# A change to a kernel

A Trainium2 kernel in raw Bass. Each change is traced through the code before it is run; then its result is given, and at the end why.

## The inputs

From the reference program:

~~~python
D_MODEL = 1024
BATCH = 1
SEQ = 256
DEPTH = 2
MEM_LEN = 256
HEAD_DIM = 64
ROPE_THETA = 10000.0
NORM_EPS = 1e-6
BLOCK = 128
SWA_HEADS = 8
SWA_KV_HEADS = 2
SWA_WINDOW = 128
MLA_HEADS = 8
MLA_Q_RANK = 384
MLA_KV_RANK = 256
MLA_NOPE_DIM = 64
MLA_ROPE_DIM = 32
MLA_V_DIM = 64
A_Q = SWA_HEADS * HEAD_DIM
A_KV = SWA_KV_HEADS * HEAD_DIM
EVEN_IN = A_Q + 2 * A_KV + MLA_Q_RANK + MLA_KV_RANK + MLA_ROPE_DIM
EVEN_SPLITS = [A_Q, A_Q + A_KV, A_Q + 2 * A_KV, A_Q + 2 * A_KV + MLA_Q_RANK,
               A_Q + 2 * A_KV + MLA_Q_RANK + MLA_KV_RANK]
EVEN_OUT = SWA_HEADS * HEAD_DIM + MLA_HEADS * MLA_V_DIM
DIL_HEADS = D_MODEL // HEAD_DIM
DIL_PATTERNS = ((128, 1), (512, 4), (2048, 16))
X_HEADS = 4
X_HEAD_DIM = 128
FFN_HIDDEN = -(-8 * D_MODEL // (3 * 256)) * 256
GRID_W = 64
CTX_LEN = 256
EPS = 1e-6
POOL_WINDOWS = (2, 4, 8, 16)
POOL_GROUPS = 4
POOL_GROUP_DIM = D_MODEL // 16
POOL_WIDTH = POOL_GROUPS * POOL_GROUP_DIM
SGU_CHUNK = 128
SGU_HEADS = 4
NA_KH = 8
def setup_inputs(seed=0):
    out = dict(first_inputs(seed))
    for name, value in second_inputs(seed + 1).items():
        if name != "x":
            out[name + "_2"] = value
    return out
def setup_inputs(seed=0):
    import zlib
    import numpy as np
    out = dict(_drawn_inputs(seed))
    spreads = {}
    factors = {'l0_mix_norm': 8.0,
     'l0_sinks': 7.463,
     'l0_q_norm': 8.0,
     'l0_kv_norm': 8.0,
     'l0_x_norm': 8.0,
     'l0_mem_norm': 8.0,
     'l0_ffn_norm': 6.231,
     'l1_mix_norm': 8.0,
     'l1_x_norm': 8.0,
     'l1_mem_norm': 8.0,
     'l1_ffn_norm': 6.571,
     'ctx_2': 21.48,
     'pool_scale_2': 2.708,
     'na_rpb_2': 7.528,
     'c_ctx_2': 8.0}
    for name, (base, spread) in spreads.items():
        noise = np.random.default_rng([zlib.crc32(name.encode()), seed]).standard_normal(out[name].shape)
        drawn = base * np.exp(spread * noise) if base else spread * noise
        out[name] = jnp.asarray(drawn.astype(out[name].dtype))
    for name, factor in factors.items():
        out[name] = (out[name] * factor).astype(out[name].dtype)
    return out
~~~

## The kernel

This version passes the check below. Parts that the changes do not touch are left out, as marked.

~~~python
from contextlib import ExitStack
import numpy as np
import concourse.bass as bass
from concourse import mybir
F32 = mybir.dt.float32
F32R = mybir.dt.float32r
I32 = mybir.dt.int32
ACT = mybir.ActivationFunctionType
ALU = mybir.AluOpType
AX = mybir.AxisListType
P = 128
D = 1024
KD = D // P
S = 256
# ... lines 15 to 108 left out
def build(nc, A, out):
    vcol = vec_columns()
    ctx = ExitStack()
    with ctx:
# ... lines 113 to 121 left out
        WL = sb("w_low", [P, NSPLIT, SLOT], F32R)
# ... lines 123 to 146 left out
        SKEW = nc.dram_tensor("skew", [2, 120, 64, 127], F32, kind="Internal").ap()
        def const(name, rows=P):
            lo, hi = CONST_COLS[name]
            return CST[0:rows, lo:hi]
        ident, ones = const("ident"), const("ones")
        row_of_two = [bass.AP(tensor=ident.tensor, offset=ident.offset + e, ap=[[ident.ap[0][0], 2], [0, 64]])
                      for e in range(2)]
        def view(t, base, shape, p0=0, p1=P):
            n = 1
            for x in t.shape[1:]:
                n *= x
            dims, step = [], 1
            for k in reversed(shape):
                dims.insert(0, [step, k])
                step *= k
            assert base + step <= n
            return bass.AP(tensor=t[:].tensor, offset=p0 * n + base, ap=[[n, p1 - p0]] + dims)
        TMP = view(PT, 2 * BANK, (2, BANK))
        OTHER = [view(PT, BANK * i, (2, S)) for i in range(2)]
        def wk(base, *shape, **kw):
            return view(WK, base, shape, **kw)
        class Pair:
            def __init__(self, high, low):
                self.high, self.low = high, low
            def tokens(self, lo, hi):
                return Pair(self.high[:, :, lo:hi], self.low[:, :, lo:hi])
            def tiles(self, lo, hi):
                return Pair(self.high[:, lo:hi, :], self.low[:, lo:hi, :])
        class Rows:
            def __init__(self, first, rest, n):
                self.first, self.rest, self.n = first, rest, n
            def __getitem__(self, at):
                p, k, c = at
                return self.first[p, k, c] if k < self.n else self.rest[p, k, c]
        def merged(T):
            n = 2048 // T
            a = hr(2048, n, T)
            return Pair(Rows(a.high, AT[:, 0], n), Rows(a.low, AT[:, 1], n))
        def hr(base, tiles, T):
            return Pair(view(HR, base, (tiles, T)), view(HR, 4096 + base, (tiles, T)))
        at_pair = Pair(AT[:, 0], AT[:, 1])
        nat = [wk(2048 * i, NB, D) for i in range(3)]
        raw_vec = wk(6144, 2, P)
        memt = view(BIAS, 2048, (KD, S))
        memn = view(BIAS, 0, (KD, S))
        q_t = lambda tiles, T: wk(0, tiles, T)
        k_t = lambda tiles, T: wk(2048, tiles, T)
        swa_k = wk(1024, 2, S)
        va = wk(1536, NB, P)
        kr = wk(1792, 1, S, p0=64, p1=96)
        kr_turned = wk(3328, 1, S, p0=64, p1=96)
        cq = wk(2048, 3, S)
        ckv = wk(2816, 2, S)
        sq_cq, sq_ckv = wk(3328, 3, S), view(BIAS, 2048, (2, S))
        mv = wk(2048, NB, 512)
        mq = wk(4352, MLA_H, S)
        mk = view(BIAS, 2048, (MLA_H, S))
        v_dil = wk(4096, NB, D)
        v_x = wk(3072, NB, 512)
        v_na = wk(4096, 2 * NB, 512)
        sq1 = wk(4352, KD, S)
        sq_x = view(BIAS, 0, (KD, S))
        sq2 = wk(0, KD, 2 * S)
        sq_ctx, sq_row = wk(0, KD, S), wk(1024, KD, S)
        sq_last = view(SM, 0, (KD, S))
        sq_half = (wk(0, KD, S), sq_last)
        pn = wk(0, 4, S)
        u_t = lambda T: wk(1024, 2, T)
        vs = wk(2048, 4, S)
        pool_a = wk(3072, NB, 4, S)
        po = wk(5120, 2, 2 * S)
        y_t = lambda T: wk(0, KD, T)
        out_nat, out_gain = wk(0, NB, D), wk(2048, D)
        OUT_T = ((PSS[0], PSO), (PSS[1], PST))
        lines = wk(0, 2, 127, p1=120)
        def vectors(q):
            return 2 if q < 4 else 1
        def mod_sum(q, s):
            if q == 0:
                return wk((4 + s) * D, D)
            if q == 1:
                return view(MASK, 0, (D,)) if s else view(ROPE, 0, (D,))
            return wk(D * (q - 2), D) if s else (view(ROPE, 0, (D,)) if q % 2 == 0 else wk(2 * D, D))
        sgu_b = PT[0:2, 0, 0, 0:S]
        sgu_rows = bass.AP(tensor=sgu_b.tensor, offset=sgu_b.offset,
                           ap=[list(sgu_b.ap[0]), [P, 2], [0, NB], [1, P]])
        sgu_t = view(MASK, 0, (4, P))
        raw_sgu = view(MASK, 512, (4, P))
        wpool = view(MASK, 1024, (2, P))
        ot = hr(0, 8, S)
        cqn, ckvn = hr(2048, 3, S), hr(2816, 2, S)
        ot_na = lambda T: hr(0, 4, T)
        pot = lambda T: hr(2048, 2, T)
        sot = lambda T: hr(3072, 2, T)
        hidden = lambda c, T: hr(2048 * (c % 2), 2048 // T, T)
        order = []
        def kp(w):
            return w.rearrange("(k p) n -> p k n", p=P)
        def part(src, base, n, at=0):
            return (base, n, at, src)
        def unit(*parts, words=SLOT, split=True):
            order.append((split, words, parts))
        def full(w, cols=256):
            kt = w.shape[0] // P
            for c in range(0, w.shape[1], cols):
                unit(part(kp(w)[:, :, c:c + cols], 0, cols), words=kt * cols)
        mod_units = [(0, c) for c in range(0, 4 * D, 256)]
        mod_used, ahead = [], []
        def modulation(n):
            for l, c in mod_units[len(mod_used):len(mod_used) + n]:
                unit(part(kp(A["w_mod_2"][l])[:, :, c:c + 256], 0, 256), split=False)
                mod_used.append(1)
        MODS = 8
        late_mods, EARLY = [], 16
        def beside(l, t):
            return l == 0 and 4 <= t < 4 + EARLY
        def late_modulation():
            at = len(late_mods)
            if at < EARLY + 16:
                q, j, n = at // 8, at % 8, 1
            else:
                q, j, n = 4 + (at - EARLY - 16) // 4, 2 * ((at - EARLY - 16) % 4), 2
            l, c = (0, q + 4) if q < 2 else (1, q - 2)
            unit(part(kp(A["w_mod_2"][l])[:, j:j + n, D * c:D * c + D], 0, D), words=n * D, split=False)
# ... lines 271 to 280 left out
        w = kp(A["l0_w_in"])
# ... lines 282 to 288 left out
        unit(part(kp(A["l0_w_uq"])[:, :, 0:576], 0, 576), words=3 * 576)
        unit(part(kp(A["l0_w_uq"])[:, :, 576:768], 0, 192), words=3 * 192)
        unit(part(kp(A["l0_w_ukv"]), 0, 1024))
        for l in range(2):
            n = f"l{l}_"
            if l:
                full(A["l1_w_qkv"])
            modulation(MODS)
            full(A[n + "w_out"])
            w = kp(A[n + "w_xkv"])
            for c in (0, 256, 512):
                unit(part(w[:, :, c:c + 256], 0, 256))
            full(A[n + "w_xq"])
            unit(part(w[:, :, 768:1024], 0, 256))
            full(A[n + "w_xo"], 512)
            for kind, c in ffn_turns:
                first, tiles = FFN_CHUNKS[c]
                if kind == "in":
                    for m in range(first, first + tiles, 2):
                        for name in ("w_gate", "w_up"):
                            unit(part(kp(A[n + name])[:, :, P * m:P * m + 256], 0, 256))
                else:
                    for m in range(0, D, 256):
                        unit(part(kp(A[n + "w_down"])[:, first:first + tiles, m:m + 256], 0, 256), words=tiles * 256)
        BR = (("w_pool_out_2", 2), ("w_sgu_out_2", 2), ("w_attn_out_2", 4))
        for l in range(2):
            T = 2 * S if l == 0 else S
            w = kp(A["w_in_2"][l])
# ... lines 317 to 320 left out
            for b, (name, kt) in enumerate(BR):
                for m in range(0, D, P):
                    unit(part(w[:, :, 2304 + b * D + m:2304 + b * D + m + P], 0, P),
                         part(kp(A[name][l])[:, :, m:m + P], 8 * P, P), words=(8 + kt) * P)
                    if beside(l, KD * b + m // P):
                        late_modulation()
            full(A["w_o_2"][l])
            tiles = 2048 // T
            for kind, c in ffn2_turns(T):
                if kind == "in":
                    for m in range(P * tiles * c, P * tiles * (c + 1), 256):
                        unit(part(kp(A["w_ff1_2"][l])[:, :, m:m + 256], 0, 256))
                        if l == 0:
                            late_modulation()
                else:
                    cols = SLOT // tiles
                    for m in range(0, D, cols):
                        unit(part(kp(A["w_ff2_2"][l])[:, tiles * c:tiles * (c + 1), m:m + cols], 0, cols))
# ... lines 339 to 366 left out
        pieces, raw_at, landed, after, arrivals = {}, {}, {}, {}, []
# ... lines 368 to 382 left out
        split_pieces = []
        for u in split_ids:
            split_pieces.append((split_pieces[-1] if split_pieces else 0) + len(pieces[u]))
# ... lines 386 to 446 left out
        w_low = sem("w_low_done")
# ... lines 448 to 481 left out
        skew_w = sem("skew_w")
# ... lines 483 to 487 left out
        pad_zero = sem("pad_zero")
# ... lines 489 to 495 left out
        ffn_split, bias_split, tables_free = [], [], []
# ... lines 497 to 543 left out
        def _(pe):
# ... lines 545 to 550 left out
            def take(kt, n, base=0):
# ... lines 552 to 555 left out
                pe.wait_ge(w_low, split_pieces[s])
# ... lines 557 to 920 left out
            for l in range(2):
# ... lines 922 to 1012 left out
                ffn_split.append(st["split"])
# ... lines 1014 to 1016 left out
                for kind, c in ffn_turns:
# ... lines 1018 to 1029 left out
                    else:
                        need(done[c])
                        if l and (kind, c) == ffn_turns[-2]:
                            mean_square(sq_ctx, KD, S)
# ... lines 1034 to 1039 left out
            for l in range(2):
                T = 2 * S if l == 0 else S
                blocks = list(range(T // P))
                if l == 0:
# ... lines 1044 to 1046 left out
                    mean_square(sq_row, KD, S)
# ... lines 1048 to 1144 left out
                        if l == 0 and t in early_rows:
                            late_rows(early_rows.index(t))
                        if l == 0 and t - 1 in early_rows:
                            late_columns(early_rows.index(t - 1))
                base = st["store"]
                st["store"] += KD
                if l:
                    side_by_side(4, merged(T), ready=lambda k: base + k + 1)
                else:
                    project(4, merged(T), T, ready=lambda k: base + k + 1)
                mean_square(sq2 if T == 2 * S else sq1, KD, T, busy=5)
                keep_busy(12 if T == 2 * S else 8, PSO)
                spread(T)
                keep_busy(24 if T == 2 * S else 14, PSO)
                ready = by_tile(T)
                tiles = 2048 // T
                done = {}
                if l == 0:
                    tables_free.append(st["split"] + 8)
                pe.wait_ge(max_done, st["task"])
                def step():
                    if l == 0:
                        assert not order[st["unit"]][0]
                        st["unit"] += 1
                        st["steps"] += 1
                        late_step(st["steps"])
                for kind, c in ffn2_turns(T):
                    if kind == "in":
                        for m in range(tiles // 2):
                            if l:
                                side_by_side(1, at_pair, ready=ready)
                            else:
                                project(1, at_pair, T, ready=ready)
                            ready = None
                            step()
                        st["store"] += tiles * T // BANK
                        done[c] = st["store"]
                    else:
                        need(done[c])
                        cols = SLOT // tiles
                        last = l == 1 and (kind, c) == ffn2_turns(T)[-1]
                        if l == 0 and (kind, c) == ffn2_turns(T)[-1]:
                            last_product(hidden(c, T), step)
                            continue
                        for m in range(D // cols):
                            if l:
                                side_by_side(1, hidden(c, T), kt=tiles)
                            else:
                                project(1, hidden(c, T), T, m=cols // P, kt=tiles)
                            step()
                            if last and m:
                                turn_out(m - 1, st["acc"] - 3)
                        if last:
                            turn_out(3, st["acc"] - 1)
            assert st["unit"] == len(order)
        @block.gpsimd
        def _(pool):
            st = {"phase": 0, "rot": 0, "task": 0, "acc": 0, "swaps": 0}
# ... lines 1203 to 1219 stand in the diff
                for g, r in zip(rotated[name] if name else raw, raw):
                    if name:
                        pool.wait_ge(acc_full, g + 1)
                    else:
                        n = st["swaps"]
                        st["swaps"] += 1
                        pool.wait_ge(exchanged[n % 2], 64 * (n // 2 + 1))
                    nc.gpsimd.tensor_tensor(r, r, cosv(r), ALU.mult).then_inc(rot_done, 1)
                    st["rot"] += 1
                    pool.wait_ge(rot_done, st["rot"])
            def attention(tasks, lead=None):
                slots, first = prob_slots(tasks), st["task"]
                for n, t in enumerate(tasks):
                    if n == 2 and lead is not None:
                        lead()
                    pool.wait_ge(inv_done, first + n + 1)
                    p = slots[n % len(slots)][:, 0:t["first"]]
# ... lines 1237 to 1244 stand in the diff
                                      ap=[[126, 64], [15 * 64 * 127, NA_H], [1, 64]])
                        dst = BIAS[64 * (r % 2):64 * (r % 2) + 64, r // 2, :, 64 * i:64 * i + 64]
                        pool.dma_start(dst, src).then_inc(bias_in, 16)
                pool.wait_ge(bias_in, 16 * 16 * (l + 1))
                win = const("window")
                for i in range(NB * NA_H):
                    pool.wait_ge(w_low, split_pieces[bias_split[l] + i])
                    row = BIAS[:, i // NA_H, i % NA_H, :]
                    nc.gpsimd.tensor_tensor(row, row, win, ALU.add).then_inc(bias_done, 1)
            pool.wait_ge(sin_done, 1)
# ... lines 1255 to 1261 stand in the diff
            pool.wait_ge(o_full, st["task"])
            for l in range(2):
                if l:
# ... lines 1265 to 1270 stand in the diff
        def _(act):
            st = {"phase": 0, "chain": 0, "acc": 0, "task": 0, "sig": 0, "split": 0, "store": 0, "res": [], "lot": 0,
                  "pair": 0, "roots": 0, "swaps": 0, "steps": EARLY}
            go = lambda: fence(act, st)
            for done, src, dst in (
                    (ident_in, A["consts"][:, 0:P], CST[:, 0:P]),
                    (first_in, A["vec_a"], raw_vec[0:117, 0, :]), (first_in, A["vec_b"], raw_vec[0:116, 1, :]),
                    (first_in, A["consts"][:, P:NFIRST], CST[:, P:NFIRST]),
                    (const_in, bass.AP(tensor=A["positions"].tensor, offset=0, ap=[[0, P], [1, S]]),
                     SM[:, 2, 0:S].bitcast(I32)),
                    (const_in, A["consts"][:, NFIRST:NCONST], CST[:, NFIRST:NCONST])):
                act.dma_start(dst, src).then_inc(done, 16)
            def bank():
                g = st["acc"]
                st["acc"] += 1
                act.wait_ge(acc_full, g + 1)
                return PSACC[g % 4], acc_free[g % 4]
            def split_piece(s, n):
                u = split_ids[s]
                w0, nw, _ = pieces[u][n]
                act.wait_ge(w_full[landed[u, n][0]], landed[u, n][1])
                r = raw_at[u, n]
                nc.scalar.activation(WH[:, s % NSPLIT, w0:w0 + nw], RAW[:, r:r + nw], ACT.Copy).then_inc(w_high, 1)
            def split(n=1):
                for _ in range(n):
                    s = st["split"]
                    if s >= len(split_ids):
                        return
                    st["split"] += 1
                    u = split_ids[s]
                    if s >= NSPLIT:
                        act.wait_ge(*split_free[s - NSPLIT])
                    for n in range(len(pieces[u])):
                        split_piece(s, n)
            def copy_out(dst, src=lambda b: b[:, 0:BANK], scale=1.0):
                b, free = bank()
                nc.scalar.activation(dst, src(b), ACT.Copy, scale=scale).then_inc(free, 1)
            def second_halves(dst):
                for j in range(2):
                    b, free = bank()
                    nc.scalar.activation(dst[:, S * j:S * j + S], b[:, S:2 * S], ACT.Copy).then_inc(relu_done, 1)
            def exchange(raw, g):
                n = st["swaps"]
                st["swaps"] += 1
                act.wait_ge(acc_free[g % 4], g // 4 + 1)
                if n > 1:
                    act.wait_ge(rope_done, 16 + n - 1)
                dst = OTHER[n % 2]
                for lo in range(4):
                    to = slice(64 * (lo // 2) + lo % 2, 64 * (lo // 2) + 64, 2)
                    of = slice(64 * (lo // 2) + (lo % 2 ^ 1), 64 * (lo // 2) + 64, 2)
                    act.dma_start(dst[to], raw[of]).then_inc(exchanged[n % 2], 16)
            def residual(n):
                st["res"] = list(range(st["acc"], st["acc"] + n))
                st["acc"] += n
            def squares(src, sq, nt, T, res=False):
                nc.scalar.activation(SCRATCH[:, st["roots"] % 11:st["roots"] % 11 + 1], EPSC[:], ACT.Sqrt)
# ... lines 1328 to 1473 left out
            act.wait_ge(pad_zero, 2)
# ... lines 1475 to 1485 left out
            for l in range(2):
# ... lines 1487 to 1567 left out
                first = 2 * st["res"]
                residual(6)
                split(3)
                st["res"] = first + st["res"]
                squares(XC, sq1, KD, S, res=True)
                copy_out(k_t(4, S)[:, 0:2, :], shape2)
                split()
                root(KD, S)
                todo = norm_chunks(S)
                highs(todo[0:3])
                copy_out(k_t(4, S)[:, 2:4, :], shape2)
                split()
                highs(todo[3:5])
                def vx_lead(i):
                    copy_out(v_x[:, :, S * i:S * i + S], shape2)
                    split()
                vx_lead(0)
                for i in range(2):
                    copy_out(q_t(4, S)[:, 2 * i:2 * i + 2, :], shape2, 128 ** -0.5)
                    split()
                attention(x_tasks, lead=lambda: vx_lead(1))
                gained_highs(2, vcol[f"l{l}_ffn_norm"])
                split()
                for kind, c in ffn_turns:
                    tiles = FFN_CHUNKS[c][1]
                    if kind == "in":
                        for m in range(0, tiles, 2):
                            i = st["sig"] % 2
                            second_halves(SM[:, i, :])
                            if m == c == 0:
                                root(KD, S)
                                split()
                            split()
                            st["sig"] += 1
                            act.wait_ge(gate_scaled, st["sig"])
                            nc.scalar.activation(SM[:, i, :], SM[:, i, :], ACT.Silu).then_inc(gated, 1)
                            act.wait_ge(stored, st["store"] - 1)
                            second_halves(TMP[:, st["store"] % 2, :])
                            if m or c:
                                split()
                            highs([hidden(c, S).tiles(m, m + 2)])
                    elif (kind, c) == ffn_turns[-1]:
                        act.wait_ge(gain_done, 3)
                        if l:
                            residual_squares(4, sq_row, S, gain=ROOTED)
                        else:
                            gained_highs(4, vcol["l1_mix_norm"], n=8)
                    elif l and (kind, c) == ffn_turns[-2]:
                        nc.scalar.activation(SCRATCH[:, st["roots"] % 11:st["roots"] % 11 + 1], EPSC[:], ACT.Sqrt)
                        st["roots"] += 1
                        root(KD, S, at=S)
                        st["acc"] += 4
                        split(2)
                        for i in range(2):
                            shifted_highs(0, 0, S, mem_chunks()[i:i + 1], 1, 2 * i)
                            split()
                        shifted_highs(0, 0, S, mem_chunks()[2:4], 1, 4)
                    elif l and (kind, c) == ffn_turns[2]:
# ... lines 1626 to 1631 stand in the diff
                        st["acc"] += 8
                        split(4)
            split()
            for l in range(2):
                T = 2 * S if l == 0 else S
                if l == 0:
                    copy_out(pn[:, 2:4, :], shape2)
                    root(KD, S, bias=EPS2)
                    shifted_highs(0, 0, S)
                    copy_out(vs[:, 2:4, :], shape2)
                    for k in range(KD):
                        nc.scalar.activation(sq_last[:, k, :], XC[:, k, 0:S], ACT.Square).then_inc(sq_done, 1)
                copy_out(pn[:, 0:2, :], shape2)
                split()
                copy_out(vs[:, 0:2, :], shape2)
                split()
                if l == 0:
                    root(KD, S, at=P)
                copy_out(sgu_t, shape(4))
                nb = T // P
                act.wait_ge(bn_done, 4 if l == 0 else 6)
                nc.scalar.activation(BN[:, 0:nb, 8], BN[:, 0:nb, 7], ACT.Sqrt, bias=EPSC[:]).then_inc(ln_root, 1)
                for m in banks(2, T):
                    copy_out(u_t(T)[:, m[0]:m[-1] + 1, :], shape(len(m)))
                if l:
                    root(KD, S, at=S)
                split()
                for s in range(T // S):
                    copy_out(po[:, :, S * s:S * s + S], shape2)
                for s in range(T // S):
                    g = st["acc"]
                    st["acc"] += 1
                    highs([pot(T).tokens(S * s, S * s + S)], ready=(acc_free[g % 4], g // 4 + 1))
                if l:
                    shifted_highs(1, 0, S, mem_chunks()[0:2], 1, 0)
                for s in range(T // S):
                    g = st["acc"]
                    st["acc"] += 1
                    highs([sot(T).tokens(S * s, S * s + S)], ready=(acc_free[g % 4], g // 4 + 1))
                if l:
                    shifted_highs(1, 0, S, mem_chunks()[2:4], 1, 4)
                for i in range(2):
                    for m in banks(2, T):
                        copy_out(q_t(4, T)[:, 2 * i + m[0]:2 * i + m[-1] + 1, :], shape(len(m)), 64 ** -0.5)
                    split()
                    exchange(na_raw(T)[i], st["acc"] - 1)
                for i in range(2):
                    for m in range(2):
                        copy_out(k_t(4, 2 * S)[:, 2 * i + m, :])
                    split()
                    exchange(na_raw(T)[2 + i], st["acc"] - 1)
                def na_lead(i):
                    for j in range(2):
                        copy_out(v_na[:, 2 * j:2 * j + 2, S * i:S * i + S], shape2)
                    split()
                na_lead(0)
                attention(na_tasks(l), lead=lambda: na_lead(1))
                for b3 in range(3):
                    for m in range(KD):
                        if l == 0 and KD * b3 + m - 1 in early_rows:
                            late_copy(early_rows.index(KD * b3 + m - 1))
                        b, free = bank()
                        i = st["sig"]
                        if b3 or m >= 2:
                            g = st["acc"] - 1 - 3
                            act.wait_ge(acc_free[g % 4], g // 4 + 1)
                        nc.scalar.activation(SM[:, i % 2, 0:T], b[:, 0:T], ACT.Sigmoid).then_inc(free, 1)
                        st["sig"] += 1
                        st["acc"] += 1
                        if b3 == 2:
                            for k in merge_turns(T)[m]:
                                merged_high(T, k)
                        split()
# ... lines 1705 to 1780 left out
        def _(dve):
# ... lines 1782 to 1798 left out
            def split_piece(s, n):
                u = split_ids[s]
                w0, nw, _ = pieces[u][n]
                done = split_pieces[s] - len(pieces[u]) + n + 1
                dve.wait_ge(w_high, done)
                r, c = raw_at[u, n], slice(w0, w0 + nw)
                V.tensor_tensor(WL[:, s % NSPLIT, c], RAW[:, r:r + nw], WH[:, s % NSPLIT, c].bitcast(F32),
                                ALU.subtract).then_inc(w_low, 1)
                raw_free[u, n] = (w_low, done)
# ... lines 1808 to 2169 left out
                    link(V.scalar_tensor_tensor(ang, turns, -c, ang, ALU.mult, ALU.add))
                if i % 2:
                    link(V.tensor_scalar(ang, ang, float(np.pi / 2), None, ALU.add))
                link(V.tensor_scalar(ang, ang, 3.1415925, -3.1415925, ALU.min, ALU.max))
                if i == 3:
                    V.tensor_copy(STAT[:, 0, 0:1], ROPE[:, 0, 0:1]).then_inc(angles, 1)
            for k in range(KD):
                g = st["acc"] + k // 2
                dve.wait_ge(acc_free[g % 4], g // 4 + 1)
                V.tensor_tensor(sq_x[:, k, :], XC[:, k, 0:S], XC[:, k, 0:S], ALU.mult).then_inc(sq_done, 1)
            st["acc"] += 5
            for l in range(2):
                if l == 0:
                    inverted(S)
                    split_piece(0, 0)
                    spreaded()
                    norm_tiles(XC, norm_chunks(S), S, vcol["l0_mix_norm"], lead=lambda: split_piece(0, 1))
                    st["split"] += 1
                    split()
                    angle(0)
                    split()
                    angle(1)
                    split()
                    st["acc"] += 6
                    plain_norm(memt, memn, at=S)
                    split()
                    memory(0, 0, 2)
                    angle(2)
                    angle(3)
                    split()
                    memory(0, 2, 4)
                    split()
                    dve.wait_ge(masks_in, 32)
                    V.tensor_scalar(SINK[:, 1, :], SINK[:, 0, :], -1.0, None, ALU.mult)
                    st["acc"] += 8
                    rstd(S)
                    gain_tiles(cq, chunks(cqn, 3, S), S, vcol["l0_q_norm"])
                    split()
                    flush()
                    st["acc"] += 1
                    dve.wait_ge(sin_done, 1)
                    rope(swa_raw[0:1], sin64)
                    split()
                    rope(swa_raw[1:3], sin64)
                    st["acc"] += 2
                    rstd(S, S)
                    gain_tiles(ckv, chunks(ckvn, 2, S), S, vcol["l0_kv_norm"], at=S)
                    flush()
                    st["acc"] += 2 + 4
                    split()
                    attention(swa_tasks + mla_tasks, MODS,
                              lead=lambda: rope(mla_raw[0:4], sin_mla),
                              between=(key_turned, key_spread))
                    st["acc"] += 2
                else:
                    g = st["acc"]
                    st["acc"] += 1
                    split()
# ... lines 2228 to 2234 stand in the diff
                            times_row(dil_raw[i], st["acc"], 64 ** -0.5 if i < 4 else 1.0)
                        st["acc"] += 1
                        split()
                        if i > 1:
                            rope(dil_raw[i - 2:i - 1], sin64)
                        if 2 <= i < 6:
                            memory(1, i - 2, i - 1)
                    attention(dil_tasks, MODS)
                    st["acc"] += 2
                for m in banks(8, S):
                    if m[0]:
                        residual_sums(m, None)
                    else:
                        residual_bank(m, None, S)
                    split()
                st["acc"] += 1
                split()
                norm(XC, norm_chunks(S), S, vcol[f"l{l}_x_norm"], halfway=split)
                split(2)
                attention(x_tasks, both=True)
                st["acc"] += 3 + 2
                gain = vcol[f"l{l}_ffn_norm"]
                for m in banks(8, S):
                    residual_bank(m, None, S)
                    if m[0]:
                        gained_low([m[0] - 2, m[0] - 1], gain)
                    if m[0] == 2:
                        split()
                gained_low([KD - 2, KD - 1], gain)
                split()
                for kind, c in ffn_turns:
                    tiles = FFN_CHUNKS[c][1]
                    if kind == "in":
                        for m in range(0, tiles, 2):
                            raw_gate = SM[:, st["sig"] % 2, :]
                            gate = raw_gate.rearrange("p (a n) -> p a n", a=2)
                            st["sig"] += 1
                            first_halves(raw_gate)
                            if m == c == 0:
                                inverted(S)
                                split()
                                rooted_row()
                            V.tensor_tensor(gate, gate, RROW2, ALU.mult).then_inc(gate_scaled, 1)
                            split()
                            dve.wait_ge(gated, st["sig"])
                            link(V.tensor_tensor(gate, gate, RROW2, ALU.mult))
                            i = room()
                            d = hidden(c, S).tiles(m, m + 2)
                            up = TMP[:, i % 2, :]
                            first_halves(up)
                            V.tensor_tensor(up, raw_gate, up, ALU.mult).then_inc(val_done, 1)
                            pending.append((i, d, None))
                            if m or c:
                                split()
                            flush()
                    else:
                        early = l == 1 and (kind, c) == ffn_turns[-2]
# ... lines 2292 to 2448 left out
                                st["sig"] += 1
                                late_op()
                                pending.append((i, hidden(c, T).tiles(m + n[0], m + n[-1] + 1), None))
                                flush()
                            split()
                    else:
                        if l == 0 and (kind, c) == ffn2_turns(T)[-1]:
                            mod_gain(1, 0)
                        nu = D * tiles // SLOT
                        nbk = 8 * T // BANK
                        last = l == 1 and (kind, c) == ffn2_turns(T)[-1]
                        if l == 0 and (kind, c) == ffn2_turns(T)[-1]:
                            singles = single_chunks()
                            for i in range(4):
                                residual_half(2 * i, 48 * l + 40, 0)
                                late_op()
                            late_known(6)
                            residual_half(0, 48 * l + 40, 1)
                            inverted(S)
                            spreaded()
                            mod_tiles(1, 0, singles[0:2], S, hold=True)
                            residual_half(2, 48 * l + 40, 1)
                            mod_tiles(1, 0, singles[2:3], S, k=2, hold=True)
                            split()
                            mod_tiles(1, 0, singles[3:8], S, k=3)
                            split()
                            residual_half(4, 48 * l + 40, 1)
                            late_known(7)
                            residual_half(6, 48 * l + 40, 1)
                            continue
                        for i in range(nu):
                            for m in banks(8, T)[i * nbk // nu:(i + 1) * nbk // nu]:
                                if l:
                                    residual_sums(m, 48 * l + 40)
                                else:
                                    residual_bank(m, 48 * l + 40, T)
                                    if m[0] % 2 == 0:
                                        late_op()
                            if i < nu - 1 or (kind, c) != ffn2_turns(T)[-1]:
                                split()
                            if last and i:
                                final_tiles(i - 1)
                        if last:
                            final_tiles(3)
            dve.wait_ge(fin_sq, 8)
            V.tensor_reduce(RCOL, STAT[:, 0:2, 0:4], AX.X, ALU.add).then_inc(fin_root, 1)
            dve.wait_ge(fin_root, 2)
            V.reciprocal(RCOL, RCOL).then_inc(fin_root, 1)
            dve.wait_ge(fin_root, 3)
            for j in range(2):
                y = out_nat[:, 0, BANK * j:BANK * j + BANK]
                if j == 0:
                    dve.wait_ge(fin_y, 8)
                V.tensor_scalar(y, y, RCOL[:, 0:1], None, ALU.mult).then_inc(fin_half, 1)
            assert st["split"] == len(split_ids)
        @block.sync
        def _(sp):
            def rows(name):
# ... lines 2507 to 2513 stand in the diff
                    sp.dma_start(wpool[lo:lo + 64, g // 2, lo:lo + 64], A["w_pool_2"][l, g]).then_inc(b2_in, 16)
                sp.dma_start(sgu_b.rearrange("e (i p) -> e i p", i=2),
                             A["sgu_b_2"][l].rearrange("(i e) p -> e i p", e=2)).then_inc(b2_in, 16)
                sp.dma_start(pool_a, A["pool_m"].rearrange("p (b g t) -> p b g t", b=NB, g=4)).then_inc(b2_in, 16)
            sp.dma_start(nat[0], rows("x")).then_inc(x_in, 16)
            for at, i in enumerate(landing):
                for l in range(2):
                    if i == split_ids[tables_free[l] + 6]:
                        small_tables(l)
                if at == NSPLIT:
                    sp.dma_start(nat[1], rows("mem")).then_inc(mem_in, 16)
                    sp.dma_start(nat[2], rows("ctx_2")).then_inc(ctx_in, 16)
                    sp.dma_start(MASK[:], A["masks"]).then_inc(masks_in, 16)
                    sp.dma_start(SINK[:, 0, :], bass.AP(tensor=A["l0_sinks"].tensor, offset=0, ap=[[0, P], [1, SWA_H]]))\
                        .then_inc(masks_in, 16)
                for n, (_, words, parts) in enumerate(pieces[i]):
                    last = {}
                    for p in after[i, n]:
                        done, value = raw_free[p]
                        last[done] = max(last.get(done, 0), value)
                    for done, value in last.items():
                        sp.wait_ge(done, value)
                    r, full = raw_at[i, n], w_full[landed[i, n][0]]
                    for width, col, src in parts:
                        piece = RAW[:, r:r + words].rearrange("p (k n) -> p k n", n=width)
                        sp.dma_start(piece[:, :, col:col + src.shape[2]], src).then_inc(full, 16)
            first = [r for v, r in VEC_A]
            row = sum(first[:[v for v, r in VEC_A].index("final_g_2")])
            sp.dma_start(out_gain, bass.AP(tensor=A["vec_a"].tensor, offset=row * P, ap=[[0, P], [1, D]]))\
                .then_inc(gain_in, 16)
            for j in range(2):
                sp.wait_ge(fin_half, j + 1)
                sp.dma_start(out[0, 0:P, BANK * j:BANK * j + BANK], out_nat[:, 0, BANK * j:BANK * j + BANK])\
                    .then_inc(out_sem2, 16)
            sp.wait_ge(out_sem2, 32)
_DIRECT = ["x", "mem", "positions", "l0_w_in", "l0_sinks", "l0_w_uq", "l0_w_ukv", "l0_w_out", "l0_w_xq", "l0_w_xkv",
           "l0_w_xo", "l0_w_gate", "l0_w_up", "l0_w_down", "l1_w_qkv", "l1_w_out", "l1_w_xq", "l1_w_xkv", "l1_w_xo",
           "l1_w_gate", "l1_w_up", "l1_w_down", "ctx_2", "w_mod_2", "w_in_2", "w_pool_2", "sgu_w_2", "sgu_b_2",
           "na_rpb_2", "w_pool_out_2", "w_sgu_out_2", "w_attn_out_2", "w_o_2", "w_ff1_2", "w_ff2_2"]
def kernel(**inputs):
    import concourse.bacc as _bacc
    from concourse.bass_utils import run_bass_kernel_spmd as _run
    nc = _bacc.Bacc("TRN2", target_bir_lowering=False, num_devices=1)
    host = {name: np.ascontiguousarray(inputs[name]) for name in _DIRECT}
    for name, vecs in (("vec_a", VEC_A), ("vec_b", VEC_B)):
        host[name] = np.concatenate([np.asarray(inputs[v]).reshape(-1, P) for v, _ in vecs], axis=0)
    host["consts"], host["masks"], host["pool_m"] = constants(), masks(), pool_matrices()
    arrays, args = {}, {}
    for name, a in host.items():
        arrays["in_" + name] = a
        args[name] = nc.dram_tensor("in_" + name, a.shape, mybir.dt.from_np(a.dtype), kind="ExternalInput").ap()
    out = nc.dram_tensor("out_0", (1, S, D), F32, kind="ExternalOutput").ap()
    build(nc, args, out)
    r = _run(nc, [arrays], core_ids=[0])
    return r.results[0]["out_0"]
~~~

## The check

Each version is built for the chip and then run in the instruction-level simulator with its race detector on. The run must end, and the outputs must be finite and agree with the reference within bounds. A version can fail by a data race, a semaphore race, a deadlock, NaN or inf, wrong values, a read of memory that it has not written, or a refusal by the build. The simulator fills memory that was never written with NaN and refuses most reads of bytes that still belong to an earlier tile. The race detector takes semaphore waits and drains, with what follows from them, as order. Queue order serves between TensorE's matmuls and transposes, except in the row-tile case below; on another engine it does not order a compute instruction's write after an earlier compute instruction's read, whatever the distance. It also counts as data races, when nothing orders them, two engines on one PSUM bank and 32-partition quadrant, reads included; two matmuls from different row tiles of one tiling mode into one bank and quadrant; and two Pool instructions in which different Q7 cores both read or both write the same 16 partitions, the cores being counted from each operand's start partition. A wait on an engine's compute instruction covers its earlier compute instructions. Most reads of SBUF or PSUM bytes last written under another tensor's name are refused, padding included.

## Change 1, to the kernel above

~~~diff
--- before.py
+++ after.py
@@ -1203,17 +1203,14 @@
             go = lambda: fence(pool, st)
             nc.gpsimd.memset(EPSC[:], EPS).then_inc(pad_zero, 1)
             nc.gpsimd.memset(SILC[:], 0.0).then_inc(pad_zero, 1)
-            def skew():
+            def skew(l):
                 pool.wait_ge(o_full, st["task"])
-                nc.gpsimd.memset(lines, 0.0).then_inc(pad_zero, 1)
-                pool.wait_ge(pad_zero, 3)
-                for l in range(2):
-                    pool.dma_start(lines[:, l, 48:79],
-                                   A["na_rpb_2"][l].rearrange("h r c -> (h r) c")).then_inc(skew_w, 16)
-                pool.wait_ge(skew_w, 32)
-                for i in range(16):
-                    pool.wait_ge(w_low, split_pieces[ffn_split[0] + 2 * i - 1])
-                    l, j = i // 8, i % 8
+                nc.gpsimd.memset(lines[:, l, :], 0.0).then_inc(pad_zero, 1)
+                pool.wait_ge(pad_zero, 3 + 2 * l)
+                pool.dma_start(lines[:, l, 48:79], A["na_rpb_2"][l].rearrange("h r c -> (h r) c")).then_inc(skew_w, 16)
+                pool.wait_ge(skew_w, 16 * (9 * l + 1))
+                for j in range(8):
+                    pool.wait_ge(w_low, split_pieces[ffn_split[l] + 16 * l + 4 * j - 1])
                     src = bass.AP(tensor=WK[:].tensor, offset=127 * l, ap=[[6400, 120], [0, 8], [1, 127]])
                     pool.dma_start(SKEW[l][:, 8 * j:8 * j + 8, :], src).then_inc(skew_w, 16)
             def rope(raw, cosv, name):
@@ -1237,8 +1234,7 @@
                     nc.gpsimd.tensor_scalar(p, p, STAT[:, n % len(slots), 6:7], None, ALU.mult).then_inc(p_done, 1)
                 st["task"] += len(tasks)
             def bias(l):
-                if l == 0:
-                    pool.wait_ge(skew_w, 16 * 18)
+                pool.wait_ge(skew_w, 16 * 9 * (l + 1))
                 for r in range(4):
                     for i in range(4):
                         src = bass.AP(tensor=SKEW.tensor, offset=(l * 120 + i + 7 - r) * 64 * 127 + 63,
@@ -1255,7 +1251,7 @@
             rope(swa_raw, cos64, "swa")
             attention(swa_tasks + mla_tasks, lead=lambda: rope(mla_raw, cos_mla, "mla"))
             st["task"] += X_H
-            skew()
+            skew(0)
             rope(dil_raw, cos64, "dil")
             attention(dil_tasks)
             st["task"] += X_H
@@ -1265,6 +1261,8 @@
                     pool.wait_ge(max_done, st["task"])
                 nc.gpsimd.memset(wpool, 0.0).then_inc(pad_zero, 1)
                 bias(l)
+                if l == 0:
+                    skew(1)
                 rope(na_raw(2 * S if l == 0 else S), cos_axial, None)
                 attention(na_tasks(l))
         @block.scalar
@@ -1626,6 +1624,8 @@
                         st["acc"] += 8
                         split(2)
                         for k in range(KD):
+                            if k == 0:
+                                act.wait_ge(skew_w, 16 * 18)
                             nc.scalar.activation(sq_ctx[:, k, :], XC[:, k, S:2 * S], ACT.Square).then_inc(sq_done, 1)
                         split(2)
                     else:
@@ -2228,7 +2228,7 @@
                     inverted(S)
                     split()
                     rooted_row(column=True)
-                    dve.wait_ge(skew_w, 16 * 18)
+                    dve.wait_ge(skew_w, 16 * 9)
                     times_row(dil_raw[0], g, 64 ** -0.5)
                     for i in range(1, 10):
                         if i < 8:
@@ -2507,7 +2507,7 @@
                 return A[name][0].rearrange("(b p) d -> p b d", p=P)
             def small_tables(l):
                 sp.wait_ge(w_low, split_pieces[tables_free[l]])
-                sp.wait_ge(pad_zero, 4 + l)
+                sp.wait_ge(pad_zero, 4 + 2 * l)
                 sp.dma_start(raw_sgu, A["sgu_w_2"][l].rearrange("h p q -> p h q")).then_inc(sgu_in, 16)
                 for g in range(4):
                     lo = 64 * (g % 2)
~~~

### Trace

1. The diff, hunk by hunk.
   - Pool `skew` becomes `skew(l)`. One layer of `lines` (WK columns 127*l to 127*l+126, partitions 0 to 119) is zeroed, loaded and expanded by eight DMAs. It touches `pad_zero`, `skew_w` and `w_low`.
   - `bias(l)` waits `skew_w` at 144*(l+1) instead of 288 once.
   - Pool calls `skew(0)` at the old place.
   - Pool calls `skew(1)` after `bias(0)` in the last loop.
   - ACT gets `act.wait_ge(skew_w, 16 * 18)` before its first write to `sq_ctx` (WK 0 to 2047).
   - DVE's wait before `times_row(dil_raw[0], ...)` falls from 288 to 144.
   - Sync's `small_tables` waits `pad_zero` at 4+2*l instead of 4+l.

2. `pad_zero` count. Two memsets (EPSC, SILC) give 2. `skew(0)` gives 3 and waits 3. The `wpool` memset for l=0 gives 4, and `small_tables(0)` waits 4. `skew(1)` gives 5 and waits 3+2=5. The `wpool` memset for l=1 gives 6, and `small_tables(1)` waits 6. Without the change to 4+2*l, the old value 5 would have been met by the `lines` memset. The new values agree with the increments. ACT's `pad_zero` 2 is unaffected.

3. `skew_w` count. Each call issues one load and eight expansions, nine increments of 16. `skew(0)`: the load reaches 16 and the wait is 16*(0+1)=16; the end is 144. `skew(1)`: the load takes it to 160 and the wait is 16*(9+1)=160; the end is 288. `bias(0)` has waited for 144 before `skew(1)` starts, so the layer-0 DMAs have all landed and cannot fill the 160. The Trainium skill ("DMA: Bandwidth & Descriptors") warns that DMAs in flight sharing a semaphore can satisfy an intermediate value early; here each wait equals the full total of what has been issued. This closes.

4. Operands. `lines[:, l, :]` is 120 partitions from 0 with 127 fp32 elements, written by a Pool memset in SBUF, which is legal. The DMA source offset 127*l with row step 6400 names the same row. The memset covers the columns outside 48:79, so the expansion reads written bytes. The bounds are inside the tensor.

5. `skew(0)` pacing. The waits are `split_pieces[ffn_split[0] + 4*j - 1]`: j=0 gives -1, j=3 gives +11, j=7 gives +27. The old last trip, i=15, was +29. Is unit +27 split before DVE reaches its wait of 144 in the next layer? The FFN has 2816/128 = 22 hidden tiles. "in" units come as two per two tiles, 22 in all. "out" units come as 1024/256 = 4 per chunk, and `words=tiles * 256` within a slot puts at least three chunks there if the slot is 2048 words. With three chunks the FFN holds 34 units. DVE's wait is past the FFN of l=0, so unit +27 has been taken by PE, hence split. The lowered value 144 then covers layer 0 of the expansion, which reads WK before `dil_raw[0]` writes there. This closes.

6. Now `skew(1)` pacing. The wait is `split_pieces[ffn_split[l] + 16 * l + 4 * j - 1]` with l=1: j=0 gives ffn_split[1]+15, j=3 gives +27, j=7 gives +16+28-1 = +43. Units after the FFN of l=1 start at +34, so +43 is about ten units into the second model's weights. The last DMA, whose completion makes 288, is issued only after the low half of unit +43 is written.

7. Who waits for 288, and where? ACT in the branch `elif l and (kind, c) == ffn_turns[2]` of the layer-1 FFN, and later Pool itself in `bias(1)`. The `in` case is tested first, so `ffn_turns[2]` is an "out" turn; at most two "in" turns precede it, of at most eight units each. ACT runs `st["acc"] += 8`, `split(2)`, then the wait for 288. The question is whether unit ffn_split[1]+43 can already have been split by ACT.

8. `w_low` comes from DVE's `split_piece`, which first does `dve.wait_ge(w_high, done)`. `w_high` for a unit is incremented only by ACT's `activation(WH[...], RAW[...]...)`. ACT calls these in its own program order, so a unit ACT has not reached before the wait cannot be split while ACT stands there.

9. How far ahead may ACT be? `act.wait_ge(*split_free[s - NSPLIT])` bounds it to NSPLIT units past what PE has finished. `NSPLIT` is in left-out lines, but WH and WL each hold NSPLIT slots. A full unit is 8*256 = 2048 fp32 words, 8 KiB per partition, so one slot costs 16 KiB in the pair. About 208 KiB is usable per partition by the Trainium skill ("SBUF — State Buffer"), so NSPLIT is at most 13, before WK's 25 KiB and everything else.

10. How far may PE be? The two "in" turns are 16 units and the "out" turn 4, reaching +20. In turn 3 PE needs accumulator banks that are freed only after ACT's `second_halves`, so with four banks it finishes one gate and one up unit at the most, near +22. Even with 13 slots ACT could hold units up to about +35. By ACT's own calls, the two "in" turns make about 16 splits, plus two here, on top of its lead when the FFN starts. Reaching +43 would need a lead of some 25 slots.

11. Is `ffn_split[1]` perhaps recorded earlier than the FFN? It is appended on PE from `st["split"]` directly before `for kind, c in ffn_turns:`, after the rest of layer 1. A few units of difference would not cover the gap. `split_pieces` is indexed by unit, cumulative over its pieces, so the wait needs every piece up to that unit.

12. The cycle: ACT waits for `skew_w` 288. The last expansion waits on Pool for `w_low` of unit +43. DVE waits for `w_high` of that unit. ACT would produce it only after its wait. The trips j=6 (+39) and j=7 (+43) are both out of reach. No schedule breaks this.

13. Further places. Pool must also get through `bias(0)`, whose waits use `bias_split[0]`, appended in left-out lines; any value beyond ACT's reach only adds a second cycle. Before the stop, the `skew(1)` memset touches WK 127 to 253. Layer 1's cross-attention queries `q_t(4, S)` stood there, and `pool.wait_ge(o_full, st["task"])` covers their use. `skew(1)` waits on it again. `sq_ctx` is not yet written, because ACT is held by the new wait. No earlier race shows in the printed lines.

14. Weighing. The counts of `pad_zero` and `skew_w` are right, and layer 0's part works. The fault is the pacing of `skew(1)` against ACT's new wait in the same FFN: it asks for splits that ACT makes only after that wait. It is certain on every schedule and is met before any output. The forecast is a deadlock.

Verdict before the run: it deadlocks (chance of passing: 3 in 100).

### Result

The version deadlocked.

~~~text
DeadlockException: Deadlock detected!
simulate(): machine quiescent with 17 timeline(s) still parked — deadlock:
  core 0 I-13513: parked on SemWait { wait: SyncWait { sync_type: semaphore, id: 118, ant_name: Some("w_low_done"), wait_mode: sem_ge_imm, wait_value: Some(207), wait_reg: None }, receive_overhead_ns: 8 }
  core 0 I-15037: parked on SemWait { wait: SyncWait { sync_type: semaphore, id: 159, ant_name: Some("skew_w"), wait_mode: sem_ge_imm, wait_value: Some(288), wait_reg: None }, receive_overhead_ns: 8 }
  core 0 I-18776: parked on SemWait { wait: SyncWait { sync_type: semaphore, id: 117, ant_name: Some("w_high_done"), wait_mode: sem_ge_imm, wait_value: Some(200), wait_reg: None }, receive_overhead_ns: 7 }
[cut]
~~~

## Trying a fix

Step 12 found the cycle. ACT's skew_w wait is the 288; DVE's split_piece wait is w_high_done 200; w_low_done 207 is likely a paced trip of Pool's skew(1). The rest is cut. Repair: pace layer 1 within units split earlier, ahead of bias(0).

~~~diff
--- before.py
+++ after.py
@@ -1211,5 +1211,5 @@
                 pool.wait_ge(skew_w, 16 * (9 * l + 1))
                 for j in range(8):
-                    pool.wait_ge(w_low, split_pieces[ffn_split[l] + 16 * l + 4 * j - 1])
+                    pool.wait_ge(w_low, split_pieces[ffn_split[l] + (1 if l else 4) * j - 1])
                     src = bass.AP(tensor=WK[:].tensor, offset=127 * l, ap=[[6400, 120], [0, 8], [1, 127]])
                     pool.dma_start(SKEW[l][:, 8 * j:8 * j + 8, :], src).then_inc(skew_w, 16)
@@ -1261,7 +1261,7 @@
                     pool.wait_ge(max_done, st["task"])
                 nc.gpsimd.memset(wpool, 0.0).then_inc(pad_zero, 1)
-                bias(l)
                 if l == 0:
                     skew(1)
+                bias(l)
                 rope(na_raw(2 * S if l == 0 else S), cos_axial, None)
                 attention(na_tasks(l))
~~~

Layer 1's trips now ask for units up to ffn_split[1]+6, which the two "in" turns before ACT's wait should already have consumed, and the unprinted bias_split no longer stands before them. pad_zero still reads 4 after wpool and 5 after lines; skew_w still waits for full totals of 160 and 288. The risks are an unprinted use of WK columns 127 to 253 early in that FFN, and the order of the 144 waits. Both look covered. Chance of passing: 83 in 100.

The patched version passed the check.

The run confirms that the patch cures the cycle; it was not run on a chip. ACT's wait for 288 stays and each layer keeps its own `skew`. Layer 1 gives up its later, wider pacing, +15 to +43 for -1 to +6, and its place behind `bias(0)`. That move guards against the left-out `bias_split`, a guess; no run tested either hunk alone, so its need is not proven.

## Why change 1 failed

The rule comes from the code: a semaphore wait must not depend, directly or through other engines, on increments that its own engine issues after it. Before the change, both layers' expansions were issued in one call, paced by the layer-0 FFN, and DVE waited for all of them before `dil_raw[0]`, long before `sq_ctx`. A chip would hang too; the Trainium skill's "Debugging Trainium Hangs" lists unsatisfiable semaphore waits as a cause.

The trace in hindsight. The forecast was right, by the real cause. Steps 7, 8 and 12 decided it.

Steps 9 and 10 rested on left-out lines for `NSPLIT` and the chunk sizes. Step 13 left `bias_split[0]` open, and it stays open: the patched version runs `skew(1)` ahead of `bias(0)`, so its pass does not tell whether those waits could be met while ACT stood in the FFN. Nor do the printed lines settle whether the wait for `w_low_done` 207 is a trip of `skew(1)` or a wait in `bias(0)`; either leaves ACT's 288 out of reach.

Step 3 took the landing of the layer-0 DMAs from the wait in `bias(0)`. In the patched version that wait comes later. DVE's wait for 144 in layer 1, which precedes the `o_full` count that Pool awaits, gives that order instead, and 160 is still the full total issued.

To carry over. When a wait is added on an engine that also produces the increments pacing the awaited work, count how far that engine has got at the wait and compare it with the last paced value.
